# A change to a kernel

A Trainium2 kernel in raw Bass. Each change is traced through the code before it is run; then its result is given, and at the end why.

## The inputs

From the reference program:

~~~python
D_MODEL = 1024
BATCH = 1
SEQ = 512
DEPTH = 2
DEC_BATCH = 8
DEC_SEQ = 1
PAST_LEN = 4096
PAGE_SIZE = 128
MLA_HEADS = 8
Q_RANK = 384
KV_RANK = 256
NOPE_DIM = 64
ROPE_DIM = 32
V_DIM = 64
MLA_WIDTH = MLA_HEADS * V_DIM
ROPE_THETA = 10000.0
Q_BLOCK = 128
GMLP_GROUPS = 8
GMLP_CHUNK = 128
GMLP_WIDTH = 512
GMLP_GDIM = GMLP_WIDTH // GMLP_GROUPS
GLA_HEADS = 4
GLA_DK = 64
GLA_DV = 128
GLA_KW = GLA_HEADS * GLA_DK
GLA_VW = GLA_HEADS * GLA_DV
GLA_GATE_RANK = 16
GLA_TAU = 16.0
GLA_CHUNK = 64
N_BRANCH = 3
D_FF = ((8 * D_MODEL // 3 + 255) // 256) * 256
IN_SPLITS = (Q_RANK, KV_RANK, ROPE_DIM, GMLP_WIDTH, GMLP_WIDTH, GLA_KW, GLA_KW, GLA_VW,
             GLA_GATE_RANK, GLA_VW, N_BRANCH * D_MODEL)
D_IN = sum(IN_SPLITS)
kernel_name = 'hybrid_mla_gmlp_gla_decoder_step'
~~~

The reference program's inputs, by name, type and shape:

~~~text
x_prompt: float32 [1, 512, 1024]
x_sample: float32 [8, 1, 1024]
cache_ckv: float32 [2, 320, 128, 256]
cache_krope: float32 [2, 320, 128, 32]
state_gla: float32 [2, 8, 4, 64, 128]
page_table: int32 [8, 32]
g_mix: float32 [2, 1024]
w_in: float32 [2, 1024, 6320]
g_q: float32 [2, 384]
w_uq: float32 [2, 384, 8, 96]
g_kv: float32 [2, 256]
w_uk: float32 [2, 256, 8, 64]
w_uv: float32 [2, 256, 8, 64]
g_v: float32 [2, 512]
b_v: float32 [2, 512]
w_s: float32 [2, 8, 128, 128]
b_s: float32 [2, 8, 128]
w_a2: float32 [2, 16, 256]
b_a: float32 [2, 256]
g_gla: float32 [2, 128]
w_pa: float32 [2, 512, 1024]
w_pb: float32 [2, 512, 1024]
w_pc: float32 [2, 512, 1024]
w_o: float32 [2, 1024, 1024]
g_ffn: float32 [2, 1024]
w_gu: float32 [2, 1024, 5632]
w_down: float32 [2, 2816, 1024]
g_final: float32 [1024]
~~~

## The kernel

This version passes the check below. Parts that the changes do not touch are left out, as marked.

~~~python
import numpy as np
from contextlib import ExitStack
import concourse.bass as bass
from concourse import mybir
F32, F32R, BF16, I32 = mybir.dt.float32, mybir.dt.float32r, mybir.dt.bfloat16, mybir.dt.int32
ALU, ACT, AX = mybir.AluOpType, mybir.ActivationFunctionType, mybir.AxisListType
D, TP, TS, DEPTH, DEC = 1024, 512, 8, 2, 8
T, HT = TP + TS, (TP + TS) // 2
KD = D // 128
PAGE, NPG = 128, 32
H, QR, KVR, NOPE, ROPE = 8, 384, 256, 64, 32
GW, GH, GV = 512, 4, 128
# ... lines 13 to 37 left out
def constants():
# ... lines 39 to 65 left out
    parts = {"rot": rot, "ident": ident, "neg": neg, "tri": tri, "lev": lev,
             "fold": fold.reshape(128, 256), "new": np.concatenate([new, pick], 1)}
    return {"c_" + k: np.ascontiguousarray(v, np.float32) for k, v in parts.items()}
# ... lines 69 to 77 left out
def host_slab(name, v, l):
    def rows(w, k0, nk, cols):
        return w[l][128 * k0:128 * (k0 + nk), cols].reshape(nk, 128, -1).transpose(1, 0, 2).reshape(128, -1)
# ... lines 81 to 89 left out
    if name[0] == "q":
        d, swapped = np.arange(32), (np.arange(32) + 16) % 32
        h = int(name[1])
        parts = [np.arange(64), 64 + d, 64 + swapped] if h % 2 == 0 else [64 + d, 64 + swapped, np.arange(64)]
        return rows(v["w_uq"], 0, 3, 96 * h + np.concatenate(parts))
    if name[0] == "P":
# ... lines 96 to 118 left out
def nk_of(name):
# ... lines 120 to 123 left out
    return {"q": 3, "P": 4}.get(name[0], 8)
# ... lines 125 to 149 left out
class Signals:
    def __init__(self, nc, stack, known):
        self.nc, self.stack, self.known = nc, stack, known
        self.sems, self.count, self.at = {}, {}, {}
# ... lines 154 to 161 left out
    def mark(self, key, event=None, by=1):
        sem = self.sem(key)
        self.count[key] += by
        self.last = (key, self.count[key])
        if event is not None:
            layer = -1 if event.split()[0] in ("raw", "whi", "wlo") else self.layer
            assert (layer, event) not in self.at, event
            self.at[layer, event] = self.last
        return sem, by
    def same(self, event, other):
        self.at[self.layer, event] = self.at[self.layer, other]
    def upto(self, event, layer=None):
        if not self.known:
            return self.sem("pages_loaded"), 16
        layer = self.layer if layer is None else layer
        key, value = self.known[layer, event] if (layer, event) in self.known else self.known[-1, event]
        return self.sem(key), value
# ... lines 179 to 181 left out
def plan():
    groups, slabs, narrow = [], [], set()
    def lin(*names):
        for n in names:
            groups.append(n)
            slabs.append((n, n))
    lin("ckv0")
    groups.append("n1")
    lin("ckv1", "krA")
    groups.append("nkv")
    lin("krB", "cq0", "cq1", "cq2")
    groups.extend(["nq", "v01", "v23", "smpT"])
    slabs.append(("uv", "v23"))
    def key(j):
        groups.append(f"k{j}")
        slabs.append((f"uk{j}", f"k{j}"))
    def scores(h):
        groups.extend([f"s{h}a", f"s{h}b"])
    lin("v0", "q0", "q1")
    key(0)
    lin("v1")
    scores(0)
    lin("q2", "v2")
    for h in range(8):
        if h < 7:
            scores(h + 1)
        if h:
            groups.append(f"o{h - 1}")
        groups.append(f"pt{h}a")
        if h in PROMPT_FILLERS:
            lin(PROMPT_FILLERS[h])
        else:
            groups.extend({4: ["bm"], 5: ["ql"], 7: ["bv", "Sn"]}[h])
        if h % 2 == 0 and h < 6:
            key((h + 2) // 2)
        groups.append(f"pt{h}b")
        if h + 3 < 8:
            lin(f"q{h + 3}")
    groups.extend(["K0", "o7"])
    wide = len(groups)
    for n, name in enumerate(KEY_FILLERS):
        lin(name)
        groups.extend(f"K{w // 4}" for w in range(KEY_START[n], KEY_START[n + 1]) if w % 4 == 0)
        if n == 2:
            groups.extend(["vt01", "vt23"])
        if n == 4:
            groups.extend([f"mx{i}" for i in range(4)])
    groups.extend(["at", "as"])
    lin("g10")
    groups.extend(["pn", "pt0n", "O"])
    for c in range(8):
        if c < 7:
            groups.append(f"pt{c + 1}n")
        if c == 2:
            groups.append("bb")
# ... lines 237 to 246 stand in the diff
    groups.extend(["Kt0", "Kt1"])
    lin("P03")
    groups.extend(["U0", "U1"])
    lin("g05")
    groups.append("oc0")
    lin("P04")
    groups.extend(["no00", "no01", "oc1"])
    lin("g06")
    groups.extend(["no10", "no11"])
    lin("P05", "g07", "P06", "P07", "g20", "g21")
    for m in range(8):
        lin(f"P2{m}")
        if m < 6:
            lin(f"g2{m + 2}")
    lin(*[f"wo{m}" for m in range(8)])
    for f in range(KF):
        lin(f"gt{f}")
        if f == 0:
            groups.append("n2")
        lin(f"up{f}")
    for m in range(8):
        groups.append(f"dn{m}")
        slabs.extend((f"dn{m}{i}", f"dn{m}") for i in range(3))
    return groups, slabs, narrow
# ... lines 271 to 281 left out
def places(groups, narrow):
    at, before, held, turn = {}, {}, {}, 0
    first, used = {}, [-3, -3, -2, -2, -4, -4, -1, -1]
    for n, g in enumerate(groups):
        if prompt_banks(g):
            banks = prompt_banks(g)
        elif g[0] == "K" and g[1].isdigit():
            banks = [6 + int(g[1:]) % 2]
        elif g in ("pn", "O"):
            banks = [7]
        elif g[:2] == "pt" and g[3:] == "n":
            banks = [6]
        elif g == "D0":
            banks = [6, 7]
        elif g in ("mx1", "mx3"):
            banks = [at[f"mx{int(g[2]) - 1}"] + 1]
        elif g[:2] in ("wo", "dn"):
            banks = [2 * (int(g[2]) % 3), 2 * (int(g[2]) % 3) + 1]
        elif g in narrow:
            banks = [2 * (turn % 3), 2 * (turn % 3) + 1][:1 if g[:2] == "mx" else 2]
            turn = (turn % 3 + 1) % 3
        else:
            oldest = min(range(0, 8, 2), key=lambda b: max(used[b:b + 2]))
            banks = [oldest, oldest + 1]
        at[g] = banks[0]
        for b in [6, 7] if g in narrow else banks:
            used[b] = n
        for b in banks:
            used[b] = n
        before[g] = sorted({held[b] for b in banks if b in held}, key=groups.index)
        first[g] = [b for b in banks if b not in held]
        held.update({b: g for b in banks})
    return at, before, {g: sorted({held[b] for b in banks}, key=groups.index) for g, banks in first.items()}
def last_read(g):
    if g in ("v01", "v23") or (g[0] == "k" and g[1].isdigit()) or (g[:2] == "pt" and g[3] in "ab"):
        return f"lo {g}"
    if g[0] == "q" and g[1:].isdigit():
        return f"y {g}"
    if g[0] == "s" and g[1].isdigit():
# ... lines 321 to 328 left out
def trunk(nc, a, known):
    groups, slabs, narrow = plan()
    first_bank, before, ahead = places(groups, narrow)
# ... lines 332 to 334 left out
    with stack:
        S = Signals(nc, stack, known)
        mark, upto, own = S.mark, S.upto, S.own
# ... lines 338 to 347 left out
        hh, hl = sb("hh", [128, KD, T], F32R), sb("hl", [128, KD, T], F32R)
# ... lines 349 to 368 left out
        brh, brl = {}, {}
        cursor[0] = x_at
        brh[1], brl[1] = sb("hbh", [128, 4, T], F32R), sb("hbl", [128, 4, T], F32R)
        cursor[0] = x_at
        brh[0], brl[0] = sb("hah", [128, 4, T], F32R), sb("hal", [128, 4, T], F32R)
# ... lines 374 to 413 left out
        P = [P0, P1]
# ... lines 415 to 431 left out
        Oacc, OT = sb("Oacc", [128, KVR]), sb("OT", [128, 2, 128])
# ... lines 433 to 447 left out
        vpg.extend(sb(f"vpg{i}", [128, 4, KVR]) for i in (7, 8))
# ... lines 449 to 452 left out
        ysm = sb("ysm", [128, 4, TS])
# ... lines 454 to 462 left out
        gqs = [sb(f"gq{i}", [128, T]) for i in range(2)]
# ... lines 464 to 467 left out
        brh[2], brl[2] = sb("hch", [128, 4, T], F32R), sb("hcl", [128, 4, T], F32R)
# ... lines 469 to 478 left out
        S0, S1 = sb("S0", [128, DEC, 128]), sb("S1", [128, DEC, 128])
# ... lines 480 to 510 left out
        def bank(g, b=0):
            return PS[:, first_bank[g] + b, :]
# ... lines 513 to 554 left out
        def _(dve):
# ... lines 556 to 566 left out
            def lo(name, pieces):
                dve.wait_ge(*upto(f"hi {name}"))
# ... lines 569 to 634 left out
            for l in range(DEPTH):
# ... lines 636 to 701 left out
                def normalise(h):
# ... lines 703 to 707 left out
                    for n, i in enumerate((0, 1, 2, 3)):
# ... lines 709 to 711 left out
                        if n == 3:
                            ins.then_inc(*mark("value_ready", f"P {h}"))
# ... lines 714 to 782 left out
                def spatial():
                    dve.wait_ge(*upto("u scaled"))
                    pend = []
                    for i in range(4):
# ... lines 787 to 797 left out
                        if len(pend) == 2 or i == 3:
                            for ii, yy in (pend if i == 3 else [pend.pop(0)]):
                                dve.wait_ge(*upto(f"y hb{ii}"))
                                lo(f"hb{ii}", [(brl[1][:, ii, :], yy[:, :], brh[1][:, ii, :])])
                for n, name in enumerate(KEY_FILLERS):
# ... lines 803 to 812 left out
                    elif name[:2] == "gq":
                        dve.wait_ge(*upto("ha kept"))
                        dve.wait_ge(*upto(f"pe {name}"))
                        dve.scalar_tensor_tensor(halves(gqs[int(name[2])][:, :]), pair(name), 0.125, halves(rs[:, :]), ALU.mult, ALU.mult).then_inc(*mark("dve_evac", f"free {name}"))
# ... lines 817 to 839 left out
                def gate(j, m):
                    dve.wait_ge(*upto(f"pe g{j}{m}"))
                    dve.wait_ge(*own())
                    if (j, m) == (1, 0):
                        dve.wait_ge(*upto("lo hb3"))
                    dve.tensor_tensor(halves(gsig[m % 2][:, :]), pair(f"g{j}{m}"), halves(rs[:, :]), ALU.mult).then_inc(*mark("gate_scaled", f"gate {j}{m}"))
                def merged(j, m):
                    dve.wait_ge(*upto(f"sig {j}{m}"))
                    dve.wait_ge(*upto(f"pe P{j}{m}"))
# ... lines 849 to 852 left out
                    dve.tensor_tensor(halves(gtmp[:, :]), pair(f"P{j}{m}"), halves(gsig[m % 2][:, :]), ALU.mult).then_inc(*mark("dve_evac", f"free P{j}{m}"))
                    dve.wait_ge(*upto(f"free P{j}{m}"))
                    if j == 0:
                        dve.tensor_tensor(macc[:, m, :], macc[:, m, :], gtmp[:, :], ALU.add).then_inc(*mark("dve_step"))
                dve.wait_ge(*upto("pe at"))
                dve.tensor_scalar(ztok[:, :, :].rearrange("p (a c) d -> p a (c d)", a=2), pair("at", 512), 0.0, None, ALU.min).then_inc(*mark("value_ready", "zmin"))
# ... lines 859 to 875 left out
                def decayed(i):
# ... lines 877 to 880 left out
                    if i < 14:
                        def at(tile, odd):
                            return tile[:, 0:TP].rearrange("p (n two t) -> p n two t", two=2, t=LEVELS[i // 2])[:, :, odd, :]
                        dve.tensor_tensor(at(z, 0), at(gks[p], 0), at(d, 0), ALU.mult)
                        ins = dve.tensor_tensor(at(z, 1), at(gqs[p], 1), at(d, 1), ALU.mult)
                    else:
                        ins = dve.tensor_tensor(z[:, :], (gks if i < 16 else gqs)[p][:, 0:TP], d[:, :], ALU.mult)
# ... lines 888 to 931 left out
                dve.wait_ge(*upto("pe O"))
                dve.tensor_scalar(Oacc[:, :], bank("O")[:, 0:256], rec[:, 2:3], None, ALU.mult).then_inc(*mark("dve_step"))
                dve.wait_ge(*own())
                dve.scalar_tensor_tensor(Oacc[:, :], bank("O")[:, 256:512], rec[:, 3:4], Oacc[:, :], ALU.mult, ALU.add).then_inc(*mark("dve_evac", "free O"))
                def sample_output():
                    dve.wait_ge(*upto("pe oh"))
                    src = bank("oh")[:, 0:64].rearrange("p (m e b) -> p e m b", e=2, b=8)
                    for e in range(2):
                        r = slice(64 * e, 64 * e + 64)
                        ins = dve.tensor_copy(ysm[r, :, :], src[r, e, :, :])
                    ins.then_inc(*mark("dve_evac", "free oh"))
                    lo("ysm", [(brl[0][:, :, TP:T], ysm[:, :, :], brh[0][:, :, TP:T])])
                def sample_state(p):
                    dve.wait_ge(*upto(f"S0 {p}"))
                    dve.wait_ge(*upto(f"pe Us{p}"))
                    if p:
                        dve.wait_ge(*upto("out S1 0"))
                        dve.wait_ge(*upto("pe os0"))
                    for q in range(8):
                        ins = dve.scalar_tensor_tensor(S1[:, q, :], S0[:, q, :], efs[:, p, q:q + 1],
                                                       bank(f"Us{p}", q // 4)[:, 128 * (q % 4):128 * (q % 4) + 128],
                                                       ALU.mult, ALU.add)
                    ins.then_inc(*mark("dve_evac", f"free Us{p}"))
                def keys_by_sample(p):
                    dve.wait_ge(*upto(f"free Ks{p}"))
                    if p:
                        dve.wait_ge(*upto("pe Us0"))
# ... lines 959 to 969 left out
                dve.wait_ge(*upto("pe pt7n"))
                for p in range(2):
                    dve.wait_ge(*upto(f"pe D{p}"))
                    dve.tensor_tensor(ATd[p][:, :, :, :], pair(f"D{p}", 128).rearrange("p a (c t) -> p a c t", c=4),
                                      lev[:, 5, :].unsqueeze(1).unsqueeze(1).broadcast_to([128, 2, 4, 32]), ALU.mult).then_inc(*mark("dve_evac", f"free D{p}"))
                evac("Ot", OT[:, :, :].rearrange("p a b -> p (a b)"), bank("Ot")[:, 0:256])
                weights(si["g01"])
# ... lines 977 to 989 stand in the diff
                            difference(i + 3)
                    if n == 0:
                        keys_by_sample(0)
                    elif n == 1:
                        gated(0)
                        sample_state(0)
                    elif n == 2:
                        keys_by_sample(1)
                        weights(si["g02"])
# ... lines 999 to 1002 left out
                    elif n == 4:
                        weights(si["g03"])
# ... lines 1005 to 1007 left out
                    elif n == 6:
                        weights(si["g04"])
# ... lines 1010 to 1049 left out
                def head_low(p, e, y):
                    lo(f"hc{p}{e}", [(brl[2][:, 2 * p + e, :], y[:, :], brh[2][:, 2 * p + e, :])])
# ... lines 1052 to 1097 left out
                for m in range(8):
# ... lines 1099 to 1103 left out
                    if prev is not None:
                        lo(f"f{m - 1}", [(hl[:, m - 1, :], prev[:, :], hh[:, m - 1, :])])
                    prev = y
                lo("f7", [(hl[:, 7, :], prev[:, :], hh[:, 7, :])])
                prev = None
                for f in range(KF):
                    weights(si[f"gt{f}"])
                    if f == 0:
                        rsqrt("n2", D, 1e-6, rs)
                        dve.wait_ge(*upto("out S1 1"))
# ... lines 1114 to 1128 left out
                for m in range(8):
# ... lines 1130 to 1134 left out
                    if l + 1 < DEPTH:
# ... lines 1136 to 1138 left out
                        if prev is not None:
                            lo(f"h{m - 1}", [(hl[:, m - 1, :], prev[:, :], hh[:, m - 1, :])])
                        prev = y
                if prev is not None:
                    lo("h7", [(hl[:, 7, :], prev[:, :], hh[:, 7, :])])
# ... lines 1144 to 1157 left out
        def _(act):
# ... lines 1159 to 1182 left out
            def hi(name, pieces, after):
                for e in after:
                    act.wait_ge(*upto(e))
                for n, (dst, src) in enumerate(pieces):
                    ins = act.activation(dst, src, ACT.Copy)
                    if n == len(pieces) - 1:
                        ins.then_inc(*mark("high_ready", f"hi {name}"))
# ... lines 1190 to 1211 left out
            for l in range(DEPTH):
# ... lines 1213 to 1244 left out
                def exps(h):
# ... lines 1246 to 1249 left out
                    for n, i in enumerate((3, 0, 2, 1)):
# ... lines 1251 to 1253 left out
                        ins = act.activation(P[e][:, POFF[i]:POFF[i] + w], src, ACT.Exp, bias=nmx[e][:, i:i + 1], scale=SC,
                                             accum_out=rsum[e][:, i:i + 1])
                    ins.then_inc(*mark("act_evac", f"exp {h}"))
                def turned(h, half):
                    if half == "a":
                        hi(f"pt{h}a", [(PTh[:, 0:1024].rearrange("p (a b) -> p a b", a=2), pair(f"pt{h}a", 512))],
                           [f"pe pt{h}a"] + ([f"pe o{h - 1}"] if h else []))
                    else:
                        hi(f"pt{h}b", [(PTh[:, 1024:1280], bank(f"pt{h}b")[:, 0:256])], [f"pe pt{h}b"])
                def output(h):
                    r = slice(64 * (h % 2), 64 * (h % 2) + 64)
# ... lines 1265 to 1307 left out
                def gate(j, m):
                    weights(si[f"g{j}{m}"])
                    act.wait_ge(*upto(f"gate {j}{m}"))
                    act.activation(gsig[m % 2][:, :], gsig[m % 2][:, :], ACT.Sigmoid).then_inc(*mark("act_step", f"sig {j}{m}"))
# ... lines 1312 to 1316 left out
                for n, name in enumerate(KEY_FILLERS):
                    weights(si[name])
                    if n == 5:
                        act.wait_ge(*upto("out vs"))
                        for i in range(4):
                            y = ynext()
                            hi(f"hb{i}", [(brh[1][:, i, :], y[:, :])], [f"y hb{i}"])
# ... lines 1324 to 1334 left out
                act.activation(stok[:, :, :].rearrange("p (a c) d -> p a (c d)", a=2), pair("at", 512), ACT.Abs).then_inc(*mark("act_evac", "free at"))
# ... lines 1336 to 1388 left out
                def sample_read(p):
                    act.wait_ge(*upto(f"pe os{p}"))
                    for e in range(2):
                        ins = act.activation(gvs[p][:, e, TP:T], bank(f"os{p}", e)[:, 0:8], ACT.Copy)
                    ins.then_inc(*mark("act_evac", f"free os{p}"))
# ... lines 1394 to 1406 left out
                def head_high(p):
                    for e in range(2):
                        y = ynext()
                        if (p, e) == (0, 0):
                            act.wait_ge(*upto("out smp"))
                            act.wait_ge(*upto("out S1 1"))
                        hi(f"hc{p}{e}", [(brh[2][:, 2 * p + e, :], y[:, :])], [f"y hc{p}{e}"])
                def sample_keys(p):
                    act.wait_ge(*upto(f"pe Ks{p}"))
                    if p:
                        act.wait_ge(*upto("pe Us0"))
                    act.activation(kvs[:, :, :].rearrange("p a b -> p (a b)"), bank(f"Ks{p}")[0:8, 0:384], ACT.Copy).then_inc(*mark("act_evac", f"free Ks{p}"))
                gate(0, 0)
                for p in range(2):
                    act.wait_ge(*upto(f"pe Vt{p}"))
                    act.activation(Vts[p][:, :, :, :].rearrange("p (a c) v w -> p a (c v w)", a=2), pair(f"Vt{p}", 512), ACT.Copy).then_inc(*mark("act_evac", f"free Vt{p}"))
                for n in range(7):
                    weights(si[("g01", "P00", "g02", "P01", "g03", "P02", "g04")[n]])
                    if n == 0:
# ... lines 1426 to 1433 stand in the diff
                            decays(i)
                    if n == 2:
                        sample_keys(1)
                        gate(0, 2)
                        sample_read(0)
                    elif n == 4:
                        gate(0, 3)
                        sample_read(1)
# ... lines 1442 to 1471 left out
                for m in range(8):
                    y = ynext()
                    weights(si[f"P2{m}"])
                    if prev is not None:
                        hi(f"mix{m - 1}", [(mh[:, m - 1, :], prev[:, :])], [f"y mix{m - 1}"])
# ... lines 1477 to 1479 left out
                hi("mix7", [(mh[:, 7, :], prev[:, :])], ["y mix7"])
# ... lines 1481 to 1486 left out
                for m in range(9):
                    if m < 8:
                        weights(si[f"wo{m}"])
                    if m:
# ... lines 1491 to 1493 left out
                        hi(f"f{m - 1}", [(hh[:, m - 1, :], y[:, :])], [f"y f{m - 1}"])
                prev = None
                for f in range(KF):
                    weights(si[f"gt{f}"])
                    if f == 0:
                        rs_guess("n2")
                        act.wait_ge(*upto("out S1 1"))
                    y = ynext()
                    if prev is not None:
                        hi(f"ff{f - 1}", [(fh[:, f - 1, :], prev[:, :])], [f"y ff{f - 1}"])
# ... lines 1504 to 1507 left out
                hi(f"ff{KF - 1}", [(fh[:, KF - 1, :], prev[:, :])], [f"y ff{KF - 1}"])
                for m in range(9):
# ... lines 1510 to 1512 left out
                    if m:
                        act.wait_ge(*upto(f"free dn{m - 1}"))
                        row_square("nx", m - 1)
                        if l + 1 < DEPTH:
                            y = ynext()
                            hi(f"h{m - 1}", [(hh[:, m - 1, :], y[:, :])], [f"y h{m - 1}"])
# ... lines 1519 to 1521 left out
        def _(pe):
# ... lines 1523 to 1525 left out
            def begin(g):
                assert groups[done_groups[0]] == g, (g, groups[done_groups[0]])
                for held in before[g]:
                    pe.wait_ge(*upto(last_read(held)))
                if S.layer:
                    for held in ahead[g]:
                        pe.wait_ge(*upto(last_read(held), S.layer - 1))
                done_groups[0] += 1
            def passes(out, w, x, k, first, last):
# ... lines 1535 to 1541 stand in the diff
                for n in parts:
                    pe.wait_ge(*upto(f"wlo {S.layer * NS + si[n]}"))
                    for k in range(nk_of(n)):
                        if ready:
                            pe.wait_ge(*upto(f"{ready}{k0}", S.layer - (ready == "lo h")))
                        w = [slab(n, True)[:, k, c0:c0 + 128], slab(n, False)[:, k, c0:c0 + 128]]
                        if full == T:
                            for b in range(2):
                                c = slice(HT * b, HT * b + HT)
# ... lines 1551 to 1556 stand in the diff
                ins.then_inc(*mark("group_ready", f"pe {g}"))
            nsq = [0]
            def add_square(g, first, last):
                i = nsq[0]
                nsq[0] += 1
                pe.wait_ge(*upto(f"sq {i}"))
                for b in range(2):
                    ins = pe.matmul(bank(g, b)[:, 0:HT], ones[:, :], sq[i % 2][:, HT * b:HT * b + HT], start=first, stop=last)
                if last:
                    ins.then_inc(*mark("group_ready", f"pe {g}"))
# ... lines 1567 to 1569 left out
            def sums(g, n):
                begin(g)
                for k in range(n):
                    add_square(g, k == 0, k == n - 1)
            def turn(out, in_):
                n = in_.shape[0]
                return pe.transpose(out, in_, ident[0:n, 0:n])
            def row_sum(c, place, of, layer):
# ... lines 1578 to 1581 left out
                ins.then_inc(*mark("group_ready", f"pe {c}"))
# ... lines 1583 to 1588 left out
            for l in range(DEPTH):
# ... lines 1590 to 1592 left out
                linear("ckv0", ["ckv0"], hh, hl, ready="lo h")
                if l:
                    begin("n1")
# ... lines 1596 to 1598 left out
                linear("ckv1", ["ckv1"], hh, hl)
                linear("krA", ["krA"], hh, hl)
                begin("nkv")
                add_square("nkv", True, False)
                add_square("nkv", False, True)
                linear("krB", ["krB"], hh, hl)
                linear("cq0", ["cq0"], hh, hl)
                linear("cq1", ["cq1"], hh, hl)
                linear("cq2", ["cq2"], hh, hl)
                begin("nq")
# ... lines 1609 to 1611 left out
                for i, g in enumerate(("v01", "v23")):
                    if i:
                        add_square("nq", False, True)
                    begin(g)
                    pe.wait_ge(*upto(f"wlo {l * NS + si['uv']}"))
                    for b in range(2):
                        c = slice(128 * (2 * i + b), 128 * (2 * i + b) + 128)
# ... lines 1619 to 1621 left out
                    ins.then_inc(*mark("group_ready", f"pe {g}"))
                begin("smpT")
                pe.wait_ge(*upto("ld ident"))
                pe.wait_ge(*upto("krot"))
                for k in range(2):
                    turn(bank("smpT")[0:8, 128 * k:128 * k + 128], ckvf[:, k, TP:T])
                turn(bank("smpT")[0:8, 256:384], krot[:, TP:T]).then_inc(*mark("group_ready", "pe smpT"))
                def query(h):
                    linear(f"q{h}", [f"q{h}"], cqh, cql, ready=None if h else "lo cqn")
                def key(j):
                    linear(f"k{j}", [f"uk{j}"], ckvh, ckvl, 0, TP)
                def scores(h):
# ... lines 1634 to 1638 left out
                    begin(f"s{h}a")
                    begin(f"s{h}b")
                    for i, g, b, c in ((3, "a", 0, 0), (0, "a", 1, 0), (2, "a", 1, 128), (1, "b", 0, 0)):
                        out = bank(f"s{h}{g}", b)
                        qc, w = slice(128 * i, 128 * i + 128), 128 * (i + 1)
                        passes(out[:, c:c + w], [qxh[e][:, qc], qxl[e][:, qc]], [kxh[e][:, 0:w], kxl[e][:, 0:w]], 0, True, False)
                        ins = pe.matmul(out[:, c + w - 128:c + w], identb[:, :], negb[:, :], start=False, stop=True)
                        if i == 2:
                            ins.then_inc(*mark("group_ready", f"pe s{h}a"))
                    ins.then_inc(*mark("group_ready", f"pe s{h}b"))
                def turn_probs(h, half):
                    e = h % 2
                    if half == "a":
                        pe.wait_ge(*upto(f"P {h}"))
                        begin(f"pt{h}a")
                        for s, b, c in ((0, 0, 0), (1, 1, 0), (3, 1, 384)):
                            for i in range(s, 4):
                                ins = turn(bank(f"pt{h}a", b)[:, c + 128 * (i - s):c + 128 * (i - s) + 128],
                                           P[e][:, POFF[i] + 128 * s:POFF[i] + 128 * s + 128])
                        ins.then_inc(*mark("group_ready", f"pe pt{h}a"))
                    else:
                        begin(f"pt{h}b")
                        for i in range(2, 4):
                            ins = turn(bank(f"pt{h}b")[:, 128 * (i - 2):128 * (i - 2) + 128],
                                       P[e][:, POFF[i] + 256:POFF[i] + 384])
                        ins.then_inc(*mark("group_ready", f"pe pt{h}b"))
                def pv(h):
                    begin(f"o{h}")
                    pe.wait_ge(*upto(f"lo pt{h}a"))
                    pe.wait_ge(*upto(f"lo pt{h}b"))
                    m = slice(128 * (h // 2), 128 * (h // 2) + 128)
# ... lines 1670 to 1673 left out
                    ins.then_inc(*mark("group_ready", f"pe o{h}"))
                def latent_queries():
                    begin("ql")
                    pe.wait_ge(*upto("ld wukT"))
                    pe.wait_ge(*upto("qs 7"))
                    for m in range(4):
                        for kk in range(2):
                            for e in range(2):
                                r = slice(64 * e, 64 * e + 64)
                                out = bank("ql", e)[:, 32 * kk + 8 * m:32 * kk + 8 * m + 8]
                                ins = pe.matmul(out, wukT[r, m, kk, :], qsf[r, 2 * m + e, :], start=True, stop=True)
                        for e in range(2):
                            r = slice(64 - 64 * e, 128 - 64 * e)
                            out = bank("ql", 1 - e)[:, 64 + 8 * m:64 + 8 * m + 8]
                            ins = pe.matmul(out, fold[r, e, :], qsf[r, 2 * m + e, :], start=True, stop=True)
                    ins.then_inc(*mark("group_ready", "pe ql"))
                def new_scores():
                    begin("Sn")
# ... lines 1692 to 1698 left out
                    ins.then_inc(*mark("group_ready", "pe Sn"))
                def branch_b(name):
                    linear(name, [name], hh, hl)
# ... lines 1702 to 1712 left out
                for h in range(8):
# ... lines 1714 to 1720 left out
                    elif h == 4:
                        begin("bm")
# ... lines 1723 to 1725 left out
                        ins.then_inc(*mark("group_ready", "pe bm"))
# ... lines 1727 to 1736 left out
                def keys(w):
                    g, n = w % 2, w // 4
                    if w % 4 == 0:
                        begin(f"K{n}")
# ... lines 1741 to 1755 left out
                    else:
                        ins.then_inc(*mark("group_ready", f"pe K{n}"))
                        S.same(f"read K{w}", f"pe K{n}")
                def turn_scores(c):
                    begin(f"pt{c}n")
                    pe.wait_ge(*upto(f"exps {c}"))
                    for q in range(4):
                        ins = turn(bank(f"pt{c}n")[:, 128 * q:128 * q + 128], scs[:, 512 * c + 128 * q:512 * c + 128 * q + 128])
                    ins.then_inc(*mark("group_ready", f"pe pt{c}n"))
                def values(col):
                    c = col // 4
                    pe.wait_ge(*upto(f"free pt{c}n"))
                    for g in range(2):
                        u = 2 * col + g
                        pe.wait_ge(*upto(f"values {u}"))
                        for bj in range(4):
                            r = slice(32 * bj, 32 * bj + 32)
                            ins = pe.matmul(bank("O")[r, 256 * g:256 * g + 256], pT[c % 2][:, col % 4, r],
# ... lines 1774 to 1776 left out
                    if col == 31:
                        ins.then_inc(*mark("group_ready", "pe O"))
                def turn_values():
                    for k, g in enumerate(("vt01", "vt23")):
                        begin(g)
                        if k == 0:
                            pe.wait_ge(*upto("vn"))
                        for b in range(2):
                            for i in range(4):
                                c = 128 * (2 * k + b)
                                ins = turn(bank(g, b)[:, 128 * i:128 * i + 128], vf[:, i, c:c + 128])
                        ins.then_inc(*mark("group_ready", f"pe {g}"))
                def mix_tokens():
                    pe.wait_ge(*upto("wsT"))
                    pe.wait_ge(*upto("free vt23"))
                    for i in range(4):
                        begin(f"mx{i}")
                        for e in range(2):
                            r = slice(64 * e, 64 * e + 64)
# ... lines 1796 to 1799 left out
                        ins.then_inc(*mark("group_ready", f"pe mx{i}"))
# ... lines 1801 to 1803 left out
                for n, name in enumerate(KEY_FILLERS):
                    begin(name)
                    pe.wait_ge(*upto(f"wlo {l * NS + si[name]}"))
                    for k in range(8):
                        for b in range(2):
                            c = slice(HT * b, HT * b + HT)
                            ins = passes(bank(name, b)[:, 0:HT], [slab(name, True)[:, k, :], slab(name, False)[:, k, :]],
                                         [hh[:, k, c], hl[:, k, c]], k, k == 0, k == 7)
                        if k == 7:
                            ins.then_inc(*mark("group_ready", f"pe {name}"))
# ... lines 1814 to 1819 left out
                begin("at")
                pe.wait_ge(*upto("free ga"))
                pe.wait_ge(*upto("ld wa2"))
                for c in range(4):
                    ins = pe.matmul(bank("at", c // 2)[:, 256 * (c % 2):256 * (c % 2) + 256], ga[:, 128 * c:128 * c + 128], wa2[:, :], start=True, stop=True)
                ins.then_inc(*mark("group_ready", "pe at"))
                begin("as")
                for p in range(2):
                    ins = pe.matmul(bank("as")[:, 8 * p:8 * p + 8], wa2[:, 128 * p:128 * p + 128], ga[:, TP:T], start=True, stop=True)
                ins.then_inc(*mark("group_ready", "pe as"))
                begin("g10")
                pe.wait_ge(*upto(f"wlo {l * NS + si['g10']}"))
                for k in range(8):
                    if k == 5:
                        begin("pn")
                        pe.wait_ge(*upto("exps n"))
                        turn(bank("pn")[0:8, 0:128], sn8[:, :]).then_inc(*mark("group_ready", "pe pn"))
                        turn_scores(0)
                    for b in range(2):
                        c = slice(HT * b, HT * b + HT)
                        ins = passes(bank("g10", b)[:, 0:HT], [slab("g10", True)[:, k, :], slab("g10", False)[:, k, :]],
                                     [hh[:, k, c], hl[:, k, c]], k, k == 0, k == 7)
                ins.then_inc(*mark("group_ready", "pe g10"))
                begin("O")
                pe.wait_ge(*upto("free pn"))
                for bj in range(4):
                    r = slice(32 * bj, 32 * bj + 32)
                    pe.matmul(bank("O")[r, :].rearrange("p (g r) -> p g r", g=2), pTn[:, r],
                              smp[:, 0:256].unsqueeze(1).broadcast_to([8, 2, 256]), start=True, stop=False)
                for c in range(8):
# ... lines 1850 to 1853 left out
                    if c == 2:
                        begin("bb")
# ... lines 1856 to 1858 left out
                                ins = pe.matmul(bank("bb", p)[:, 128 * n:128 * n + 128], ztok[:, n, 128 * p:128 * p + 128], tri[:, :], start=True, stop=True)
                        ins.then_inc(*mark("group_ready", "pe bb"))
                    pe.wait_ge(*upto("lo hb3"))
                    linear(f"P1{c}", [f"P1{c}"], brh[1], brl[1])
                    values(4 * c + 2)
                    if c < 7:
                        values(4 * c + 3)
                        linear(f"g1{c + 1}", [f"g1{c + 1}"], hh, hl)
# ... lines 1867 to 1877 stand in the diff
                    pe.wait_ge(*upto("ld wuvf"))
                    for m in range(4):
                        for k in range(2):
                            x = OT[:, k, :].rearrange("p (j x g h) -> p x h g j", j=4, x=2, g=2)[:, 0, 2 * m:2 * m + 2, :, :]
                            ins = pe.matmul(bank("oh")[:, 16 * m:16 * m + 16].rearrange("p (e g j) -> p e g j", e=2, g=2),
                                            wuvf[:, k, 128 * m:128 * m + 128], x, start=k == 0, stop=k == 1)
                    ins.then_inc(*mark("group_ready", "pe oh"))
                def level(i):
                    p, z = i % 2, zzs[i % 4]
                    L = LEVELS[i // 2]
                    begin(f"L{i}")
                    pe.wait_ge(*upto(f"z {i}"))
                    for c in range(4):
                        for h in range(0, 128, max(32, 2 * L)):
                            for e in range(2):
                                r, t = slice(64 * e, 64 * e + 64), 128 * c + h
                                if L < 32:
                                    ins = pe.matmul(bank(f"L{i}", e)[h:h + 32, 32 * c:32 * c + 32], z[r, t:t + 32], z[r, t:t + 32], start=True, stop=True)
                                else:
                                    ins = pe.matmul(bank(f"L{i}", e)[h:h + L, t + L:t + 2 * L], z[r, t:t + L], z[r, t + L:t + 2 * L], start=True, stop=True)
                    ins.then_inc(*mark("group_ready", f"pe L{i}"))
                def sample_keys(p):
                    begin(f"Ks{p}")
                    turn(bank(f"Ks{p}")[0:8, 0:128], gks[p][:, TP:T])
                    for e in range(2):
                        ins = turn(bank(f"Ks{p}")[0:8, 128 + 128 * e:256 + 128 * e], gvs[p][:, e, TP:T])
                    ins.then_inc(*mark("group_ready", f"pe Ks{p}"))
                def sample_update(p):
                    begin(f"Us{p}")
                    pe.wait_ge(*upto(f"Ksel {p}"))
                    for q in range(8):
                        for e in range(2):
                            r = slice(64 * e, 64 * e + 64)
# ... lines 1911 to 1924 stand in the diff
                    pe.wait_ge(*upto(f"near {p}"))
                    pe.wait_ge(*upto(f"free L{12 + p}"))
                    for e in range(2):
                        r = slice(64 * e, 64 * e + 64)
                        for c in range(4):
                            t = slice(128 * c, 128 * c + 128)
                            ins = pe.matmul(bank(f"oc{p}", e)[:, t], Vts[p][:, c, e, :], ATs[p][:, e, c, :], start=True, stop=c == 0)
                            if c:
                                ins = pe.matmul(bank(f"oc{p}", e)[:, t], Salls[p][r, c, :], zzs[p][r, t], start=False, stop=True)
                    ins.then_inc(*mark("group_ready", f"pe oc{p}"))
                for p in range(2):
                    begin(f"Vt{p}")
                    for c in range(4):
                        for e in range(2):
# ... lines 1939 to 1945 stand in the diff
                            for e in range(2):
# ... lines 1947 to 1977 stand in the diff
                        gate(0, 4)
                for p in range(2):
                    begin(f"Kt{p}")
                    pe.wait_ge(*upto(f"z {14 + p}"))
                    for c in range(4):
                        ins = turn(bank(f"Kt{p}")[:, 128 * c:128 * c + 128], zzs[2 + p][:, 128 * c:128 * c + 128])
                    ins.then_inc(*mark("group_ready", f"pe Kt{p}"))
                branch(0, 3)
                for p in range(2):
                    begin(f"U{p}")
                    pe.wait_ge(*upto(f"free Kt{p}"))
                    pe.wait_ge(*upto(f"free Vt{p}"))
                    for e in range(2):
                        r = slice(64 * e, 64 * e + 64)
                        for c in range(4):
                            ins = pe.matmul(bank(f"U{p}")[r, 128 * c:128 * c + 128], kbts[p][:, c, r], Vts[p][:, c, e, :], start=True, stop=True)
                    ins.then_inc(*mark("group_ready", f"pe U{p}"))
                gate(0, 5)
                outputs(0)
                branch(0, 4)
# ... lines 1998 to 2003 left out
                branch(0, 5)
                gate(0, 7)
                branch(0, 6)
                branch(0, 7)
                gate(2, 0)
                gate(2, 1)
                for m in range(8):
                    branch(2, m)
                    if m < 6:
                        gate(2, m + 2)
                for m in range(8):
                    linear(f"wo{m}", [f"wo{m}"], mh, ml, ready=None if m else "lo mix")
                for f in range(KF):
                    linear(f"gt{f}", [f"gt{f}"], hh, hl, ready=None if f else "lo f")
                    if f == 0:
                        begin("n2")
                        row_sum("n2", lambda b: bank("n2", b)[:, 0:HT], "n2", l)
                    linear(f"up{f}", [f"up{f}"], hh, hl)
                for m in range(8):
                    linear(f"dn{m}", [f"dn{m}{i}" for i in range(3)], fh, fl, ready=None if m else "lo ff")
            for held in sorted({g for g in groups if first_bank[g] in (6, 7)}, key=groups.index)[-1:]:
# ... lines 2025 to 2027 left out
        def _(sp):
# ... lines 2029 to 2041 left out
            for l in range(DEPTH):
# ... lines 2043 to 2106 left out
                sp.dma_start(brl[0][:, :, 0:TP].bitcast(F32), a["ha_keep"]).then_inc(*mark("ha_back", "ha back", 16))
                sp.wait_ge(*upto("read V61"))
                sp.dma_start(S0[:, :, :], a["state_gla"][bass.ds(l, 1), :, 0:2, :, :].rearrange("a b h k v -> (a h k) b v")).then_inc(*mark("s0_loaded", "S0 0", 16))
                for p in range(2):
                    sp.wait_ge(*upto(f"free Us{p}"))
                    sp.dma_start(a["new_gla_sample"][bass.ds(l, 1), :, 2 * p:2 * p + 2, :, :].rearrange("a b h k v -> (a h k) b v"), S1[:, :, :]).then_inc(*mark("gla_s_stored", f"out S1 {p}", 16))
# ... lines 2113 to 2121 left out
                sp.wait_ge(*upto("out S1 1"))
# ... lines 2123 to 2128 left out
        def _(pool):
            S.enter(-1)
            pool.wait_ge(*upto("pages clamped"))
            for l in range(DEPTH):
# ... lines 2133 to 2168 left out
                pool.wait_ge(*upto("pe Us1"))
# ... lines 2170 to 2209 left out
~~~

## The check

Each version is built for the chip and then run in the instruction-level simulator with its race detector on. The run must end, and the outputs must be finite and agree with the reference within bounds. A version can fail by a data race, a semaphore race, a deadlock, NaN or inf, wrong values, a read of memory that it has not written, or a refusal by the build. The simulator fills memory that was never written with NaN and refuses most reads of bytes that still belong to an earlier tile.

## Change 1, to the kernel above

~~~diff
--- before.py
+++ after.py
@@ -237,10 +237,13 @@
         lin(f"P1{c}")
         lin(f"g1{c + 1}" if c < 7 else "g00")
     narrow.update(groups[wide:])
-    groups.extend(["Vt0", "Vt1", "D0", "D1", "Ot"])
+    groups.extend(["Vt0", "Vt1"])
     lin("g01")
-    between = (["oh", "Ks0"], ["P00", "Us0"], ["Ks1", "g02", "os0"], ["P01", "Us1"], ["g03", "os1"], ["P02"], ["g04"])
+    groups.extend(["D0", "D1", "Ot", "oh"])
+    between = (["Ks0"], ["Us0"], ["Ks1", "g02", "os0"], ["P01", "Us1"], ["g03", "os1"], ["P02"], ["g04"])
     for n, names in enumerate(between):
+        if n == 1:
+            lin("P00")
         groups.extend([f"L{2 * n}", f"L{2 * n + 1}"])
         for name in names:
             (lin if name[0] in "gP" else groups.append)(name)
@@ -977,13 +980,12 @@
                 for k in range(2):
                     rows = brl[0][:, 2 * k:2 * k + 2, 0:TP]
                     lo(f"ha{k}", [(rows, rows.bitcast(F32), brh[0][:, 2 * k:2 * k + 2, 0:TP])])
+                sample_output()
                 gate(0, 1)
                 for n in range(7):
                     if n < 5:
                         near(2 * n)
                         near(2 * n + 1)
-                    if n == 0:
-                        sample_output()
                     for i in (2 * n + 4, 2 * n + 5):
                         decayed(i)
                         if i + 3 < 16:
@@ -1426,8 +1428,8 @@
                         for k in range(2):
                             rows = brl[0][:, 2 * k:2 * k + 2, 0:TP].bitcast(F32)
                             hi(f"ha{k}", [(brh[0][:, 2 * k:2 * k + 2, 0:TP], rows)], ["ha back"])
+                        hi("ysm", [(brh[0][:, :, TP:T], ysm[:, :, :])], ["free oh"])
                         gate(0, 1)
-                        hi("ysm", [(brh[0][:, :, TP:T], ysm[:, :, :])], ["free oh"])
                         sample_keys(0)
                     for i in (2 * n + 7, 2 * n + 8):
                         if i < 18:
@@ -1535,7 +1537,7 @@
                 pe.matmul(out, w[0], x[0], start=first, stop=False)
                 pe.matmul(out, w[1], x[0], start=False, stop=False)
                 return pe.matmul(out, w[0], x[1], start=False, stop=last)
-            def linear(g, parts, xh, xl, c0=0, full=T, ready=None):
+            def linear(g, parts, xh, xl, c0=0, full=T, ready=None, within={}):
                 begin(g)
                 total = sum(nk_of(n) for n in parts)
                 k0 = 0
@@ -1551,6 +1553,8 @@
                                 ins = passes(bank(g, b)[:, 0:HT], w, [xh[:, k0, c], xl[:, k0, c]], k0, k0 == 0, k0 == total - 1)
                         else:
                             ins = passes(bank(g)[:, 0:full], w, [xh[:, k0, 0:full], xl[:, k0, 0:full]], k0, k0 == 0, k0 == total - 1)
+                        if k0 in within:
+                            within[k0]()
                         k0 += 1
                     if n != parts[-1]:
                         ins.then_inc(*mark("slab_read", f"read {n}"))
@@ -1867,11 +1871,11 @@
                     else:
                         linear("g00", ["g00"], hh, hl)
                         values(4 * c + 3)
-                def gate(j, m):
-                    linear(f"g{j}{m}", [f"g{j}{m}"], hh, hl)
-                def branch(j, m):
+                def gate(j, m, within={}):
+                    linear(f"g{j}{m}", [f"g{j}{m}"], hh, hl, within=within)
+                def branch(j, m, within={}):
                     pe.wait_ge(*upto("lo ysm" if j == 0 else "lo hc11"))
-                    linear(f"P{j}{m}", [f"P{j}{m}"], brh[j], brl[j])
+                    linear(f"P{j}{m}", [f"P{j}{m}"], brh[j], brl[j], within=within)
                 def sample_output():
                     begin("oh")
                     pe.wait_ge(*upto("free Ot"))
@@ -1911,14 +1915,15 @@
                             ins = pe.matmul(bank(f"Us{p}", q // 4)[r, 128 * (q % 4):128 * (q % 4) + 128], Ksel[:, q, r],
                                             kvs[:, 1 + e, :], start=True, stop=True)
                     ins.then_inc(*mark("group_ready", f"pe Us{p}"))
-                def sample_read(p):
-                    begin(f"os{p}")
-                    pe.wait_ge(*upto(f"free Us{p}"))
-                    for e in range(2):
-                        r = slice(64 * e, 64 * e + 64)
-                        for q in range(8):
-                            ins = pe.matmul(bank(f"os{p}", e)[:, q:q + 1], S1[r, q, :], gqs[p][r, TP + q:TP + q + 1], start=True, stop=True)
-                    ins.then_inc(*mark("group_ready", f"pe os{p}"))
+                def sample_read(p, e):
+                    if e == 0:
+                        begin(f"os{p}")
+                        pe.wait_ge(*upto(f"free Us{p}"))
+                    r = slice(64 * e, 64 * e + 64)
+                    for q in range(8):
+                        ins = pe.matmul(bank(f"os{p}", e)[:, q:q + 1], S1[r, q, :], gqs[p][r, TP + q:TP + q + 1], start=True, stop=True)
+                    if e:
+                        ins.then_inc(*mark("group_ready", f"pe os{p}"))
                 def outputs(p):
                     begin(f"oc{p}")
                     pe.wait_ge(*upto(f"free U{p}"))
@@ -1939,7 +1944,7 @@
                             ins = turn(bank(f"Vt{p}", c // 2)[:, 256 * (c % 2) + 128 * e:256 * (c % 2) + 128 * e + 128],
                                        gvs[p][:, e, 128 * c:128 * c + 128])
                     ins.then_inc(*mark("group_ready", f"pe Vt{p}"))
-                for p in range(2):
+                def diagonal(p):
                     begin(f"D{p}")
                     for c in range(4):
                         for h in range(0, 128, 32):
@@ -1947,31 +1952,31 @@
                                 r, t = slice(64 * e, 64 * e + 64), slice(128 * c + h, 128 * c + h + 32)
                                 ins = pe.matmul(bank(f"D{p}", e)[h:h + 32, 32 * c:32 * c + 32], gks[p][r, t], gqs[p][r, t], start=True, stop=True)
                     ins.then_inc(*mark("group_ready", f"pe D{p}"))
-                begin("Ot")
-                pe.wait_ge(*upto("free O"))
-                for k in range(2):
-                    ins = turn(bank("Ot")[:, 128 * k:128 * k + 128], Oacc[:, 128 * k:128 * k + 128])
-                ins.then_inc(*mark("group_ready", "pe Ot"))
-                gate(0, 1)
+                def diagonal_and_turn():
+                    diagonal(1)
+                    begin("Ot")
+                    pe.wait_ge(*upto("free O"))
+                    for k in range(2):
+                        ins = turn(bank("Ot")[:, 128 * k:128 * k + 128], Oacc[:, 128 * k:128 * k + 128])
+                    ins.then_inc(*mark("group_ready", "pe Ot"))
+                gate(0, 1, {1: lambda: diagonal(0), 3: diagonal_and_turn, 6: sample_output})
                 for n in range(7):
-                    level(2 * n)
-                    level(2 * n + 1)
+                    if n != 1:
+                        level(2 * n)
+                        level(2 * n + 1)
                     if n == 0:
-                        sample_output()
                         sample_keys(0)
                     elif n == 1:
-                        branch(0, 0)
+                        branch(0, 0, {0: lambda: level(2), 2: lambda: level(3)})
                         sample_update(0)
                     elif n == 2:
                         sample_keys(1)
-                        gate(0, 2)
-                        sample_read(0)
+                        gate(0, 2, {4: lambda: sample_read(0, 0), 6: lambda: sample_read(0, 1)})
                     elif n == 3:
                         branch(0, 1)
                         sample_update(1)
                     elif n == 4:
-                        gate(0, 3)
-                        sample_read(1)
+                        gate(0, 3, {4: lambda: sample_read(1, 0), 6: lambda: sample_read(1, 1)})
                     elif n == 5:
                         branch(0, 2)
                     else:
~~~

### Trace

**Step 1. The hunks.**
- `plan()`: order becomes Vt0, Vt1, g01, D0, D1, Ot, oh, then per n: L pair, Ks0; P00 ahead of L2 and L3; the rest as listed. This list also drives the banks in `places`.
- DVE: `sample_output()` moves from n == 0 of the loop to before `gate(0, 1)`; it reads bank oh, writes ysm and brl[0].
- ACT: `hi("ysm", ...)` moves before `gate(0, 1)`.
- `linear` gains `within`, callbacks after the k-th slab step, before the group's `pe` mark.
- PE `gate`/`branch` forward `within`.
- PE `sample_read(p, e)` splits by e, with begin and wait on e == 0 and mark on e == 1.
- D0/D1 become `diagonal(p)`; D1 and Ot become `diagonal_and_turn`; D0 runs within g01 at k0 = 1, D1 and Ot at 3, oh at 6. L2/L3 run within P00, os0 within g02, os1 within g03.

**Step 2. Does PE issue groups in plan order?**
`begin` asserts `groups[done_groups[0]] == g`. PE: Vt0, Vt1, g01 (begin at the head of `linear`), D0 after k0 = 1, D1 and Ot after 3, oh after 6, then k0 = 7. Loop n = 0: L0, L1, Ks0. n = 1: P00 begins, L2 after k0 = 0, L3 after k0 = 2, Us0. n = 2: L4, L5, Ks1, g02, os0 at k0 = 4. n = 3: L6, L7, P01, Us1. n = 4: L8, L9, g03, os1. n = 6: L12, L13, g04. These equal the plan, so the assertion holds. P00 has nk 4, so keys 0 and 2 are reached; g groups have nk 8, so 1, 3, 4 and 6 are reached.

**Step 3. Slab order.**
`lin` adds slabs g01, P00, g02, P01, g03, P02, g04 in that order both before and after; moving P00 relative to L groups changes no slab. The ACT `weights` tuple uses the same order. No mismatch.

**Step 4. Can a callback land on the banks of the open group?**
A group that begins inside g01 must not take g01's banks, since g01's matmuls are unfinished. `places` has no notion of an open group: it uses only `used[b] = n` at begin. The banks must be worked out.

The last narrow linears are g17, P17, g00. Each takes `[2 * (turn % 3), 2 * (turn % 3) + 1]`, and turn cycles 0, 1, 2. So they sit on three different pairs among 0/1, 2/3, 4/5: call them X (g17), Y (P17), Z (g00). Narrow groups also set `used` of 6 and 7, so banks 6/7 carry g00's index, equal to Z's.

Let g00 have index n.
- Vt0 (n+1): the else branch picks the least recently used pair, X.
- Vt1 (n+2): Y is next.
- g01 (n+3): not narrow, because `narrow.update(groups[wide:])` ran before it was appended. Z and 6/7 tie at n, and `min` over `range(0, 8, 2)` returns the first, Z.
- D0 (n+4): fixed at `[6, 7]`.
- D1 (n+5): X is n+1, Y n+2, Z n+3, 6/7 n+4, so X.
- Ot (n+6): Y at n+2 is oldest, and both its banks are marked.
- oh (n+7): X n+5, Y n+6, Z n+3, 6/7 n+4. The oldest is Z, the pair of g01.

Four groups are nested in g01 while only three other pairs exist. The one printed way out would be `prompt_banks`, whose body is left out. It is named for the prompt groups, and the explicit branches for D0, pn and O show later special cases written in `places` itself. No printed line gives oh a special bank.

**Step 5. What does begin("oh") then do?**
`held[Z]` is g01, so `before["oh"] = ["g01"]`. `begin` runs `pe.wait_ge(*upto(last_read(held)))`. The exact string for g01 is in left-out lines of `last_read`, but for a gate group the reader is DVE's `gate`, whose `tensor_tensor` reads `pair("g01")` and marks `gate 01`. That instruction follows `dve.wait_ge(*upto(f"pe g{j}{m}"))`, that is, `pe g01`.

`pe g01` is marked by `ins.then_inc(*mark("group_ready", f"pe {g}"))` after the k loop. At k0 = 6 the callback `sample_output` calls `begin("oh")` first; k0 = 7 and the increment are issued later on the same PE queue. PE waits for the reader of g01, and the reader waits for an increment behind that wait. That is a cycle.

**Step 6. Could DVE come round another way?**
DVE now runs `sample_output()` before `gate(0, 1)`, starting with `dve.wait_ge(*upto("pe oh"))`. `pe oh` is behind the stalled wait too. So DVE never reaches the reader of g01, and a second cycle closes. ACT sits at `hi("ysm", ...)` waiting for `free oh`, which DVE gives. Nothing increments any of these. If the wait were somehow absent, oh would instead overwrite columns 0:64 of a bank of an open accumulation with `start=True`, clearing the bank's bits; the wait comes first.

**Step 7. In the old order was this safe?**
Vt0 X, Vt1 Y, D0 6/7, D1 Z, Ot X, then g01 Y, complete before L0 and oh began. Its reader could run, so no cycle arose there.

**Step 8. The other nestings.**
From Step 4, L0 is on 6/7 (n+4), L1 on X, Ks0 on Y, P00 on Z, L2 on 6/7, L3 on X: P00's pair is not touched. g02 with os0 and g03 with os1 each nest one group directly after the open one, which cannot be oldest. os0 waits `free Us0`; DVE's `sample_state(0)` gives that at n == 1, needing `pe Us0`, already issued before g02. L2 and L3 need `z 2` and `z 3`, which DVE computes ahead of P00's needs. These places close.

**Step 9. D0 and Ot inside g01.**
D0 waits for the last holders of 6 and 7 (pt7n and O). Those are freed by DVE work not behind g01. D1 takes X, freed by ACT's `free Vt0` copy, and Ot takes Y, freed by `free Vt1`; ACT waits only on `pe Vt{p}`. They pass, so PE reaches k0 = 6 in layer 0.

**Step 10. Weighing.**
The order assertion, the slab order and the later nestings hold. The fault is the bank choice for oh: pair Z, still owned by the open g01, with its release only possible after PE's later increment. It is certain on every schedule unless the unseen `prompt_banks` places oh elsewhere. The forecast is a deadlock in layer 0, with PE at `begin("oh")`, DVE at `pe oh` and ACT at `free oh`.

Verdict before the run: it deadlocks (chance of passing: 9 in 100).

### Result

The version deadlocked.

~~~text
DeadlockException: Deadlock detected!
simulate(): machine quiescent with 16 timeline(s) still parked — deadlock:
  Core 0: DVE waits for PE, PE waits for DVE.
  Core 0: DVE is stuck at I-1015 (TensorCopy, 
~~~

## Trying a fix

Steps 4 to 6 found this. DVE stuck at I-1015, a TensorCopy, fits the copy in `sample_output`, which waits for `pe oh`; PE waits at `begin("oh")` for DVE to read open g01. A repair can give oh another pair: D0's, already read when `free Ot` arrives.

~~~diff
--- before.py
+++ after.py
@@ -295,5 +295,5 @@
         elif g[:2] == "pt" and g[3:] == "n":
             banks = [6]
-        elif g == "D0":
+        elif g in ("D0", "oh"):
             banks = [6, 7]
         elif g in ("mx1", "mx3"):
~~~

oh now waits for D0's reader, a DVE product ahead of the `Ot` evacuation, so nothing waits on g01 while it is open. L0 then takes g01's pair after `gate(0, 1)`; L1, Ks0, P00, L2 and L3 take X, Y, 6/7, g01's pair and X, so P00 stays untouched. The risks are a second fault behind the first, such as left-out storage shared with the earlier `ysm` write, and slab conversion order. Chance of passing: 77 in 100.

The patched version passed the check.

The run confirms that `oh` on banks 6/7 ends the deadlock and that no second fault hid behind it; the patched version was not run on a chip. The patch cures the fault. `free Ot` already comes after D0's read, so `oh` gains no new order, while L0 now waits for the reader of g01 where it waited for D0's. That D0's last read is its DVE product rests on left-out lines of `last_read`. All nestings stay.

## Why change 1 failed

The rule is in the code: `begin` makes PE wait for the last reader of the group that holds the banks, and `pe g01` is marked only after the k loop. A group begun inside g01 must therefore not be given g01's banks, yet `places` picks the oldest pair without knowing which group is open. Before the change g01 was complete before `oh` began, so its reader could run. The hang page of the Trainium skill lists unsatisfiable semaphore waits as a cause of hangs, so a chip would hang too (not run).

The trace in hindsight. Steps 4 to 6 decided it and hold: pair Z for `oh`, the wait in `begin`, and DVE standing at `pe oh` ahead of the reader of g01. Step 4 rested on the left-out `prompt_banks` and step 5 on left-out lines of `last_read`. The message's PE and DVE pair supports the second. The patch acts in a branch that is reached only when `prompt_banks` gives nothing, and its effect shows that `oh` goes past that call. The patched version still nests `oh` in g01. It shifts the banks of step 8: P00 stands on 6/7, L2 on Z and L3 on X, so the open pair is again untouched. The passing run bears out what step 8 says of os0, os1, L2 and L3 for that placement only.

To carry over. When groups are begun inside another group that is still open, run the bank allocator through all of them. Check that none receives the open group's banks, since its release cannot come before that group's final increment on the same queue.
